# A change to a kernel

A Trainium2 kernel in Tile for eight cores. Each change is traced through the code before it is run; then its result is given, and at the end why.

## The inputs

From the reference program:

~~~python
D_MODEL = 2048
BATCH = 1
SEQ = 256
DEPTH = 2
N_EVEN = (DEPTH + 1) // 2
N_ODD = DEPTH // 2
DN_ALPHA = (2.0 * DEPTH) ** 0.25
DN_BETA = (8.0 * DEPTH) ** -0.25
LN_EPS = 1e-5
CS_BLOCK = 128
POOL_WIDTH = D_MODEL // 2
POOL_WINDOWS = (2, 4, 8, 16)
POOL_GROUPS = len(POOL_WINDOWS)
POOL_GROUP_DIM = POOL_WIDTH // POOL_GROUPS
SB_HEADS = 8
SB_HEAD_DIM = (D_MODEL - POOL_WIDTH) // SB_HEADS
SB_WIDTH = SB_HEADS * SB_HEAD_DIM
SB_BLOCK = 128
EVEN_IN = POOL_WIDTH + 3 * SB_WIDTH
EVEN_MIX = POOL_WIDTH + SB_WIDTH
SGU_WIDTH = D_MODEL
SGU_GROUPS = 8
SGU_GROUP_DIM = SGU_WIDTH // SGU_GROUPS
SGU_CHUNK = 128
ODD_IN = 2 * SGU_WIDTH
FFN_DIM = 5632
N_EXPERTS = 8
TOP_K = 2
EXPERT_DIM = 1408
kernel_name = 'hybrid_pool_stickbreak_sgu_moe_deepnorm'
_first_inputs = setup_float32
_narrow_inputs = setup_float32
~~~

The reference program's inputs, by name, type and shape, before any split over the cores:

~~~text
x: bfloat16 [1, 256, 2048]
even_w_in: bfloat16 [1, 2048, 4096]
even_pool_w: bfloat16 [1, 4, 256, 256]
even_pool_scale: bfloat16 [1, 1024]
even_w_out: bfloat16 [1, 2048, 2048]
even_ln1_g: bfloat16 [1, 2048]
even_ln1_b: bfloat16 [1, 2048]
even_ffn_w_gu: bfloat16 [1, 2048, 11264]
even_ffn_w_down: bfloat16 [1, 5632, 2048]
even_ln2_g: bfloat16 [1, 2048]
even_ln2_b: bfloat16 [1, 2048]
odd_w_in: bfloat16 [1, 2048, 4096]
odd_sgu_ln_g: bfloat16 [1, 2048]
odd_sgu_ln_b: bfloat16 [1, 2048]
odd_sgu_w: bfloat16 [1, 8, 128, 128]
odd_sgu_b: bfloat16 [1, 8, 128]
odd_w_out: bfloat16 [1, 2048, 2048]
odd_ln1_g: bfloat16 [1, 2048]
odd_ln1_b: bfloat16 [1, 2048]
odd_router: bfloat16 [1, 2048, 8]
odd_moe_w_gu: bfloat16 [1, 8, 2048, 2816]
odd_moe_w_down: bfloat16 [1, 8, 1408, 2048]
odd_ln2_g: bfloat16 [1, 2048]
odd_ln2_b: bfloat16 [1, 2048]
~~~

## The kernel

This version passes the check below. Parts that the changes do not touch are left out, as marked.

~~~python
import math
import numpy as np
from concourse import mybir
import concourse.bass as bass
BF = mybir.dt.bfloat16
F32 = mybir.dt.float32
I32 = mybir.dt.int32
ACT = mybir.ActivationFunctionType
ALU = mybir.AluOpType
AX = mybir.AxisListType
G8 = [list(range(8))]
ALPHA = 4.0 ** 0.25
EPS = 1e-5
NEG = -30000.0
A8 = ("core_a", "core_b", "hbm")
def input_shard_spec():
    return {
        "even_pool_w": (None, ("core_a", "core_b"), None, "hbm"),
        "even_pool_scale": (None, A8),
        "odd_sgu_ln_g": (None, A8),
        "odd_sgu_ln_b": (None, A8),
        "odd_sgu_w": (None, A8, None, None),
        "odd_sgu_b": (None, A8, None),
        "odd_moe_w_gu": (None, A8, None, None),
        "odd_moe_w_down": (None, A8, None, None),
    }
# ... lines 27 to 40 left out
def kernel(tc, ins, outs):
    nc = tc.nc
    V, S, P, T = nc.vector, nc.scalar, nc.gpsimd, nc.tensor
# ... lines 44 to 58 left out
    def WA(name, n, off):
        return wa.tile([128, 16, n], BF, name=name, offset=off)
    def WB(name):
        return wb.tile([128, 2048], BF, name=name, tag="wb")
    SYNC, NOSYNC = mybir.DependencyClass.Sync, mybir.DependencyClass.NoSync
    def after(i, j, cls=NOSYNC):
        tc.add_manual_dep(i.ins, j.ins.name, mybir.DependencyInfo(cls, mybir.DependencyReason.DATA), reason="order")
    chain, pend = [], []
    DEPTH = 3.1
    hold = {"md"}
    def wload(us, out, in_, key=None):
        pend.append((us, out, in_, key))
# ... lines 71 to 89 left out
    def loads(us, ev=None):
        while us > 0 and pend and pend[0][3] not in hold:
            u = emit(ev)
            us -= u
            if u:
                ev = None
    def need(key):
        while any(p[3] == key for p in pend):
            emit()
# ... lines 99 to 118 left out
    band = cpool.tile([128, 2, 256], BF, name="band")
    nc.sync.dma_start(out=band[:], in_=band_d[bass.ds(pid, 1)].rearrange("a p h t -> (a p) h t"))
    poolw = cpool.tile([128, 2, 128], BF, name="poolw")
    nc.sync.dma_start(out=poolw[:], in_=ins["even_pool_w"][0, 0].rearrange("(j p) d -> p j d", p=128))
    prow = cpool.tile([1, 128], BF, name="prow")
    nc.sync.dma_start(out=prow[0:1, :], in_=ins["even_pool_scale"][0:1, :])
    ident = cpool.tile([128, 128], BF, name="ident")
    sel = cpool.tile([128, 16], BF, name="sel")
    trile = cpool.tile([128, 128], BF, name="trile")
    trilt = cpool.tile([128, 128], BF, name="trilt")
    ones_b = cpool.tile([128, 128], BF, name="ones_b")
    tri_ge = cpool.tile([128, 128], F32, name="tri_ge")
    ones = cpool.tile([128, 128], F32, name="ones")
    amask = ap_.tile([128, 384], F32, name="amask", tag="recv0")
    meanm = cpool.tile([128, 128], F32, name="meanm")
    iota = cpool.tile([128, 256], F32, name="iota")
    id32 = cpool.tile([128, 32], F32, name="id32")
    cboth = cpool.tile([128, 2], F32, name="cboth")
    V.memset(ones_b[:], 1.0)
    P.affine_select(out=ident[:], in_=ones_b[:], pattern=[[-1, 128]], compare_op=ALU.is_equal, fill=0.0, base=0, channel_multiplier=1)
# ... lines 139 to 144 left out
        P.affine_select(out=amask[:, o:o + 128], in_=amask[:, o:o + 128], pattern=[[1, 128]], compare_op=ALU.is_gt, fill=NEG, base=0, channel_multiplier=-1)
    P.affine_select(out=tri_ge[:], in_=ones[:], pattern=[[-1, 128]], compare_op=ALU.is_ge, fill=0.0, base=0, channel_multiplier=1)
    P.tensor_copy(out=id32[:], in_=ident[:, 0:32])
    P.affine_select(out=trile[:], in_=ones_b[:], pattern=[[1, 128]], compare_op=ALU.is_ge, fill=0.0, base=0, channel_multiplier=-1)
    P.affine_select(out=trilt[:], in_=ones_b[:], pattern=[[1, 128]], compare_op=ALU.is_gt, fill=0.0, base=0, channel_multiplier=-1)
# ... lines 150 to 153 left out
    vrow1 = cpool.tile([32, 128], BF, name="vrow1")
    vrow2 = cpool.tile([96, 128], BF, name="vrow2")
    lnk = ("even_ln1", "even_ln2", "odd_ln1", "odd_ln2")
    brow = ap_.tile([128, 256], BF, name="brow", tag="brow")
    brz = ap_.tile([128, 512], BF, name="brz", tag="brz")
# ... lines 159 to 168 left out
    FJ = [(o, slice(64 if o == 256 else 0, 128)) for o in (0, 128, 256, 320, 448, 576)]
    lazy = {}
    def lz(key, mk, idx):
        def f():
            if key not in lazy:
                lazy[key] = mk()
            return idx(lazy[key])
        return f
# ... lines 177 to 182 left out
    oh = cpool.tile([128, 8], F32, name="oh")
    wload(.1, oh[:], oh_d[bass.ds(pid, 1)].rearrange("a p e -> (a p) e"), "sm")
    rw = cpool.tile([128, 16, 8], BF, name="rw")
    mkrw = lambda: ap_.tile([16, 1024], BF, name="rwr", tag="hc1")
    wload(.1, lz("rwr", mkrw, lambda t: t[:]), ins["odd_router"][0].rearrange("(c p) e -> c (p e)", p=128), "sm")
    sg = cpool.tile([128, 256], BF, name="sg")
    sb_ = cpool.tile([128, 256], BF, name="sb_")
    wload(.2, sg[:], ins["odd_sgu_ln_g"][0:1, :].broadcast_to([128, 256]), "sm")
    wload(.2, sb_[:], ins["odd_sgu_ln_b"][0:1, :].broadcast_to([128, 256]), "sm")
    sbs2 = cpool.tile([1, 2, 128], BF, name="sbs2")
    for j in range(2):
        wload(.1, sbs2[:, j, :], ins["odd_sgu_b"][0, 0:1, :], "sm")
    sw = cpool.tile([128, 128], BF, name="sw")
    wload(.2, sw[:], ins["odd_sgu_w"][0, 0], "sm")
    mkbl = lambda: ap_.tile([8, 768], BF, name="bl", tag="oneg")
# ... lines 198 to 204 left out
    def wodo_load(j):
        wload(1.59, lz(f"wodo{j}", lambda j=j: WB(f"wodo{j}"), lambda t: t[:]), ins["odd_w_out"][0, bass.ds(pid * 256 + j * 128, 128), :], f"odo{j}")
    wodo_load(0)
    MG = [(0, 256, 45056, 53248), (256, 256, 61440, 69632), (512, 256, 0, 8192), (1024, 384, 77824, 32768), (768, 256, 16384, 24576)]
# ... lines 209 to 216 left out
    MJ = [(f0, f0 // 128 + k, k) for f0, n, _, _ in MG for k in range(n // 128)]
# ... lines 218 to 232 left out
    def evac(out, in_):
        flip[0] ^= 1
        if flip[0]:
            return V.tensor_copy(out=out, in_=in_)
        return S.activation(out, in_, ACT.Copy)
    epst = cpool.tile([128, 1], F32, name="epst")
    V.memset(epst[:], EPS)
    nhalf = cpool.tile([128, 1], F32, name="nhalf")
    V.memset(nhalf[:], -0.5)
    one_c = cpool.tile([128, 1], F32, name="one_c")
    V.memset(one_c[:], 1.0)
    one1 = cpool.tile([1, 1], F32, name="one1")
    V.memset(one1[:], 1.0)
    LNEXP, SILU, GELU = "natural_log_exp_and_others", "silu_and_others", "gelu_apprx_tanh_and_others"
    def preload(name, prev=None, sync=None):
        i = S.preload_act_table_set(name)
        if prev is not None:
            after(i, prev)
        if sync is not None:
            after(i, sync, SYNC)
        return i
    def ready_after(cc, rdy):
        if rdy is not None:
            for sg_ in cc.barrier_signals:
                tc.add_manual_dep(sg_, rdy.ins.name, mybir.DependencyInfo(NOSYNC, mybir.DependencyReason.DATA), reason="order")
    def exchange(h, dst, src, rdy=None, **kw):
        with tc.collective(replica_groups=G8, shared_outs=[dst], sems=1, stream=f"s{h}") as cc:
            ready_after(cc, rdy)
            cc.remote_dma_broadcast_einops(dst, src, remote_sem=cc.sems[0], **kw)
            trig = cc.last_trigger
            cc.wait_inc(cc.sems[0], 16, acquire=[dst])
        return trig
    def rs(h, part, recv, rdy=None):
        return exchange(h, recv, part, rdy, rearrange="R (S a) f -> S (R a) f", sizes={"a": 16})
    def ag(h, dst, src, rdy=None):
        return exchange(h, dst, src, rdy, repeat="R p f -> S p R f")
    def bc_tok(ap):
        return ap.unsqueeze(1).broadcast_to([128, 16, 16])
    def bc_ch(ap):
        return ap.unsqueeze(2).broadcast_to([128, 16, 16])
    def bc2(ap, n):
        return ap.unsqueeze(1).broadcast_to([128, 16, n])
    def stats(xr, sq, nm, n, wide=False, st=None):
        if st is None:
            st = ap_.tile([128, 4 * n if wide else 2 * n], F32, name=f"st{nm}", tag=f"st{nm[1:]}w" if wide else f"st{nm[1:]}")
        for s_, t in enumerate((xr, sq)):
            if wide:
                o = st[:].rearrange("p (s h b a) -> p s h b a", s=2, b=2, a=16)[:, s_, :, 0, :]
                V.tensor_reduce(out=o, in_=t.rearrange("p c (h a) -> p h a c", a=16), axis=AX.X, op=ALU.add)
            else:
                V.tensor_reduce(out=st[:, s_ * n:(s_ + 1) * n], in_=t.rearrange("p c a -> p a c"), axis=AX.X, op=ALU.add)
        return st
    pstz = {}
    def colstats(st, xr, nm, n, dep=None, wide=False, add=None, pre=None):
        pst = psm.tile([128, n + 4], F32, name=f"pst{nm}", tag="sm")
        pstz[nm] = pst
        rows = 128 if wide else n
        if wide:
            H = n // 16
# ... lines 292 to 310 left out
        k = ap_.tile([128, 8], F32, name=f"ks{nm}", tag=f"ks{nm[1:]}")
# ... lines 312 to 320 left out
    def run(gen):
        while True:
            try:
                next(gen)
            except StopIteration as e:
                return e.value
    class Norm:
        def __init__(self, nm, lk, own_in, own_out):
            self.nm, self.lk, self.own_in, self.own = nm, lk, own_in, own_out
            self.hall = [None, None]
            self.hook = None
            self.mid = None
            self.gk, self.bk = vt[:, 32 * lk:32 * lk + 16], vt[:, 32 * lk + 16:32 * lk + 32]
        def front(self, h, recv, wide=False):
            nm = f"{self.nm}{h}"
            xr = ap_.tile([128, 16, 16], F32, name=f"xr{nm}", tag=f"xr{h}")
            sq = ap_.tile([128, 16, 16], F32, name=f"sq{nm}", tag=f"sq{h}")
            px = psm.tile([128, 16, 16], F32, name=f"px{nm}", tag="sm")
# ... lines 339 to 347 left out
        def replicate(self, h, rc):
            return self.repl2(h, self.repl1(h, rc))
        def repl1(self, h, rc):
            dg = ap_.tile([16, 16], F32, name=f"dg{self.nm}{h}", tag=f"dg{h}")
            V.tensor_scalar(out=dg[:], in0=id32[0:16, 0:16], scalar1=rc, scalar2=None, op0=ALU.mult)
            return dg
        def repl2(self, h, dg):
            pr = psm.tile([128, 16], F32, name=f"pr{self.nm}{h}", tag="sm")
            T.matmul(pr[:], lhsT=ones[0:16, :], rhs=dg[:], start=True, stop=True)
            return pr
        def dmajor(self, h, recv, quota, dep=None):
# ... lines 359 to 361 left out
            hall = ap_.tile([128, 8, 16, 16], BF, name=f"hall{nm}{h}", tag=f"hall{h}")
# ... lines 363 to 372 left out
            obf = ap_.tile([128, 16, 16], BF, name=f"obf{nm}{h}", tag=f"obf{h}")
# ... lines 374 to 384 left out
        def routed(self, h, recv, quota, dep=None, rdy=None):
# ... lines 386 to 389 left out
            def opn():
                all_ = ap_.tile([128, 2064], BF, name=f"htm{nm}{h}", tag=f"hall{h}")
                cm = tc.collective(replica_groups=G8, shared_outs=[all_[:]], sems=1, stream=f"s{h}")
                return all_, cm, cm.__enter__()
            k, rc, ve = yield from colstats(st, xr[:], f"{nm}{h}", 16, dep, True, pre=(lambda: cx.append(opn())) if h else None)
            xb = ap_.tile([128, 4, 2, 2, 16], BF, name=f"xb{nm}{h}", tag=f"obf{h}")
# ... lines 396 to 402 left out
            pl = psm.tile([16, 8], F32, name=f"pl{h}", tag="sm")
            for c in range(16):
                T.matmul(pl[:], lhsT=xb[:, c // 4, c % 2, c // 2 % 2, :], rhs=rw[:, c, :], start=c == 0, stop=c == 15)
            pf = psm.tile([128, 256], F32, name=f"pf{nm}{h}", tag="sm")
# ... lines 407 to 409 left out
            tm = ap_.tile([128, 256], BF, name=f"tm{nm}{h}", tag=f"m{h}")
            lg = ap_.tile([16, 40], F32, name=f"lg{h}")
# ... lines 412 to 423 left out
            gt = ap_.tile([16, 8], F32, name=f"gt8{h}")
# ... lines 425 to 447 left out
    xT = [ap_.tile([128, 16, 128], BF, name=f"xT{h}", tag=f"hc{h}") for h in range(2)]
    for h, xt in enumerate((xt0, xt1)):
        for b in range(2):
            pt = pbig.tile([128, 8, 128], BF, name=f"pt{h}{b}", tag="big")
# ... lines 452 to 456 left out
    qk = ap_.tile([128, 2, 256], BF, name="qk", tag="u0")
    pqs = [[(psm if j else pmm).tile([128, 128], F32, name=f"pq{j}{h}", tag="sm" if j else "mm") for h in range(2)] for j in range(2)]
# ... lines 459 to 466 left out
    zz = psm.tile([128, 384], F32, name="zz", tag="sm")
    T.matmul(zz[:, 0:256], lhsT=qk[:, 1, 0:128], rhs=qk[:, 0, :], start=True, stop=True)
    T.matmul(zz[:, 256:384], lhsT=qk[:, 1, 128:256], rhs=qk[:, 0, 128:256], start=True, stop=True)
    zs = ap_.tile([128, 384], F32, name="zs", tag="g0")
    V.scalar_tensor_tensor(out=zs[:], in0=zz[:], scalar=1.0 / math.sqrt(128.0), in1=amask, op0=ALU.mult, op1=ALU.add)
    sp = ap_.tile([128, 384], F32, name="sp", tag="g1")
    ex = ap_.tile([128, 384], F32, name="ex", tag="oneg")
    S.activation(ex[:], zs[:], ACT.Abs)
    S.activation(ex[:], ex[:], ACT.Exp, scale=-1.0)
    S.activation(ex[:], ex[:], ACT.Ln, bias=one_c[:])
    pvs = [pbig.tile([128, 128], F32, name=f"pv{h}", tag="big") for h in range(2)]
    for c in range(16):
        w = wqk[c // 4][:, c % 4, :]
        for h in range(2):
            T.matmul(pvs[h][:], lhsT=xT[h][:, c, :], rhs=w[:, 256:384], start=c == 0, stop=c == 15)
    V.scalar_tensor_tensor(out=sp[:], in0=zs[:], scalar=0.0, in1=ex[:], op0=ALU.max, op1=ALU.add)
    pp = ap_.tile([128, 2, 256], BF, name="pp", tag="u1")
    ppp = [pbig.tile([128, 256], F32, name=f"ppp{h}", tag="big") for h in range(2)]
    def pool_proj(b, h):
        for c in range(8):
            T.matmul(ppp[h][:], lhsT=xT[h][:, b * 8 + c, :], rhs=wp[b][:, c, :], start=b + c == 0, stop=b + c == 8)
    pool_proj(0, 0)
    ss = psm.tile([128, 384], F32, name="ss", tag="sm")
# ... lines 490 to 493 left out
    vv = ap_.tile([128, 2, 128], BF, name="vv", tag="x1")
    for h in range(2):
        V.tensor_copy(out=vv[:, h, :], in_=pvs[h][:])
    V.tensor_tensor(out=zs[:], in0=zs[:], in1=ss[:], op=ALU.subtract)
    aa = ap_.tile([128, 384], BF, name="aa", tag="x0")
    ilast = S.activation(aa[:], zs[:], ACT.Exp)
    pool_proj(0, 1)
    pool_proj(1, 0)
    pool_proj(1, 1)
    psc = psm.tile([128, 2], BF, name="psc", tag="sm")
    T.transpose(psc[:, 0:1], prow[0:1, :], ident[0:1, 0:1])
    sc = cpool.tile([128, 1], F32, name="sc")
    V.tensor_copy(out=sc[:], in_=psc[:, 0:1])
    mixT = ap_.tile([128, 2, 256], BF, name="mixT", tag="m1")
    pov = pmm.tile([128, 256], F32, name="pov", tag="mm")
# ... lines 509 to 514 left out
    dT = ap_.tile([128, 2, 256], BF, name="dT", tag="m0")
    for j in range(2):
        pd = psm.tile([128, 256], F32, name=f"pd{j}", tag="sm")
# ... lines 518 to 524 left out
    own = ap_.tile([128, 2, 16, 16], F32, name="own")
    for h in range(2):
        P.tensor_copy(out=own[:, h], in_=xT[h][:, :, bass.ds(ppid * 16, 16)])
    py = pmm.tile([128, 256], F32, name="py", tag="mm")
    for j in range(2):
        T.matmul(py[:], lhsT=poolw[:, j, :], rhs=dT[:, j, :], start=j == 0, stop=j == 1)
    vt = cpool.tile([128, 128], F32, name="vt")
    vtb = cpool.tile([128, 16, 16], BF, name="vtb")
    def vecs(a, n, row):
        pvt = psm.tile([128, n], BF, name=f"pvt{a}", tag="sm")
        T.transpose(pvt[:], row[:], ident[0:n, 0:n])
        V.tensor_copy(out=vt[:, a:a + n], in_=pvt[:])
    V.tensor_scalar(out=mixT[:, 1, :], in0=py[:], scalar1=sc[:], scalar2=None, op0=ALU.mult)
    rst, sent = {}, {}
    def out_proj(h, lhs_list, rhs_list, nm, quota, hook=None, mid=None, act=False):
        part = ap_.tile([128, 2064], BF, name=f"part{nm}{h}", tag=f"part{h}")
        n = len(lhs_list)
        pb = [pbig.tile([128, 512], F32, name=f"pb{nm}{h}{q}", tag="big") for q in range(4)]
# ... lines 543 to 555 left out
        recv = ap_.tile([128, 2048], BF, name=f"recv{nm}{h}", tag=f"recv{h}")
# ... lines 557 to 564 left out
    ownB = ap_.tile([128, 2, 16, 16], F32, name="ownB")
# ... lines 566 to 571 left out
    def warm(n, mm=False, rhs=None, sm=False):
        pw_ = (psm if sm else pmm if mm else pbig).tile([128, 512], F32, name="pwarm", tag="sm" if sm else "mm" if mm else "big")
        for _ in range(n):
            T.matmul(pw_[:], lhsT=ident, rhs=lazy["wodd0"][:, 0:512] if rhs is None else rhs, start=True, stop=True)
    def nx(g, n=1):
        for _ in range(n):
            next(g)
# ... lines 579 to 588 left out
    actT = ap_.tile([128, 11, 256], BF, name="actT", tag="actT")
    def gu(h, j, hook=None, mid=None, split=False):
        o, ps = FJ[j]
        pg = pmm.tile([128, 2, 128], F32, name=f"pgf{h}{j}", tag="mm")
        sl = ap_.tile([128, 128], F32, name=f"slf{h}{j}", tag=f"u{j % 2}")
# ... lines 594 to 609 left out
        def post():
            V.tensor_tensor(out=actT[ps, j, h * 128:(h + 1) * 128], in0=sl[ps, :], in1=up, op=ALU.mult)
            return isl
        return post if split else post()
    def fdown(h, hook=None, mid=None):
        need("fd")
        return out_proj(h, [actT[ps, j, h * 128:(h + 1) * 128] for j, (_, ps) in enumerate(FJ)], [lazy[f"fd{j}"][ps] for j, (_, ps) in enumerate(FJ)], "b", (7.1, 4.7)[h], hook, mid)
    def wou(c):
        return lazy[f"wodd{c // 4}"][:, (c % 4) * 512:(c % 4) * 512 + 512]
    pus, vgs, balls, uTs, evg = {}, {}, {}, {}, {}
    def sgu_copy(h, qs=range(4), hc=None):
        hc = hc or ap_.tile([128, 16, 128], BF, name=f"hc{h}", tag=f"hc{h}")
        for q in qs:
            o = hc[:, 4 * q:4 * q + 4].rearrange("p c (r a) -> p c r a", a=16)
            i = nb.hall[h][:, :, 4 * q:4 * q + 4].rearrange("p r c a -> p c r a")
            if h and q > 1:
                S.activation(o, i, ACT.Copy)
            else:
                V.tensor_copy(out=o, in_=i)
        return hc
    def sgu_u(h, j):
        if j == 0:
            pus[h] = pmm.tile([128, 2, 128], F32, name=f"pu{h}", tag="mm")
        for c in range(16):
            T.matmul(pus[h][:, j, :], lhsT=wou(c)[:, j * 128:(j + 1) * 128], rhs=nb.hall[h][:, :, c, :], start=c == 0, stop=c == 15)
        if j == 1:
            uTs[h] = ap_.tile([128, 2, 128], F32, name=f"uT{h}", tag=f"u{h}")
            i = S.activation(uTs[h][:], pus[h][:], ACT.Gelu_apprx_tanh)
            after(i, pre)
            return i
    def sgu_v(h, hc):
        pvv = pmm.tile([128, 256], F32, name=f"pvv{h}", tag="mm")
        for c in range(16):
            T.matmul(pvv[:], lhsT=hc[:, c, :], rhs=wou(c)[:, 256:512], start=c == 0, stop=c == 15)
        vg = ap_.tile([128, 256], F32, name=f"vg{h}", tag=f"g{h}")
        evg[h] = S.activation(vg[:], pvv[:], ACT.Gelu_apprx_tanh)
        after(evg[h], pre)
        vgs[h] = vg
    def sgu_v2(h, rdy=None):
        vg = vgs[h]
        bst = ap_.tile([128, 6], F32, name=f"bst{h}")
        ib = V.bn_stats(out=bst[:], in_=vg[:])
        ball = ap_.tile([128, 8, 6], F32, name=f"ball{h}")
        ibs = ag(h, ball[:], bst[:], rdy)
        loads((3.9, 1.1)[h], ib if h else evg[h])
        P.tensor_tensor(out=vg[:], in0=vg[:], in1=sg[:], op=ALU.mult)
        balls[h] = ball
        return ibs
    mvs = {}
    def sgu_mixa(h):
        ball = balls[h]
        vg = vgs[h]
        mv = ap_.tile([128, 2], F32, name=f"mv{h}")
        V.bn_aggr(out=mv[:], in_=ball[:].rearrange("p r f -> p (r f)"))
        rst2 = ap_.tile([128, 2], F32, name=f"rst2{h}")
        V.tensor_scalar(out=rst2[:, 0:1], in0=mv[:, 1:2], scalar1=EPS, scalar2=None, op0=ALU.add)
        ip = P.tensor_tensor(out=rst2[:, 0:1], in0=rst2[:, 0:1], in1=nhalf[:], op=ALU.pow)
        V.tensor_scalar(out=rst2[:, 1:2], in0=mv[:, 0:1], scalar1=-1.0, scalar2=None, op0=ALU.mult)
        mvs[h] = vg, rst2
        return ip
    def sgu_mixv(h):
        vg, rst2 = mvs[h]
        d = ap_.tile([128, 256], F32, name=f"cc{h}", tag=f"m{h}")
        V.scalar_tensor_tensor(out=d[:], in0=sg[:], scalar=rst2[:, 1:2], in1=vg[:], op0=ALU.mult, op1=ALU.add)
        vln = ap_.tile([128, 256], BF, name=f"vln{h}", tag=f"vln{h}")
        V.scalar_tensor_tensor(out=vln[:], in0=d[:], scalar=rst2[:, 0:1], in1=sb_[:], op0=ALU.mult, op1=ALU.add)
        return vln
    def sgu_mixp(h, vln):
        pm = psm.tile([128, 2, 128], F32, name=f"pm{h}", tag="sm")
        T.matmul(pm[:], lhsT=ones_b[0:1, :], rhs=sbs2[:].rearrange("p j t -> p (j t)"), start=True, stop=False)
        for j in range(2):
            T.matmul(pm[:, j, :], lhsT=vln[:, j * 128:(j + 1) * 128], rhs=wT[:], start=False, stop=j == 1)
        return pm
    def sgu_mixc(h, pm):
        uT = uTs[h]
        mx = ap_.tile([128, 2, 128], BF, name=f"mx{h}", tag=f"x{h}")
        V.tensor_tensor(out=mx[:], in0=pm[:], in1=uT[:], op=ALU.mult)
        return mx
    def sgu_out(h, mx, hook=None, mid=None, act=False):
        return out_proj(h, [mx[:, j, :] for j in range(2)], [lazy["wodo0"], lazy["wodo1"]], "c", (0.8, 9.5)[h], hook, mid, act)
# ... lines 690 to 695 left out
    s84 = ap_.tile([8, 256], BF, name="s84", tag="m1")
    s8, s4 = s84[:, 0:128], s84[0:4, 128:256]
    P.tensor_copy(out=s8.rearrange("p (r a) -> p r a", r=8), in_=ident[0:8, 0:8].unsqueeze(2).broadcast_to([8, 8, 16]))
    for h in range(2):
        P.tensor_copy(out=s4[:, h * 64:h * 64 + 64].rearrange("p (r a) -> p r a", r=4), in_=ident[0:4, 0:4].unsqueeze(2).broadcast_to([4, 4, 16]))
# ... lines 701 to 703 left out
    P.tensor_copy(out=vtb[:], in_=bc_ch(vt[:, 80:96]))
# ... lines 705 to 715 left out
    cnt0 = ap_.tile([128, 1], F32, name="cntz")
    gates = []
    R = {}
    def route(h):
        htm = nn.hall[h]
        jk = ap_.tile([128, 8], F32, name=f"jk{h}")
        gt = ap_.tile([128, 1], F32, name=f"gt{h}")
        V.tensor_tensor(out=jk[:], in0=htm[:, 2048:2064].bitcast(F32), in1=oh[:], op=ALU.mult)
        V.tensor_reduce(out=gt[:], in_=jk[:], axis=AX.X, op=ALU.add)
        mkb = ap_.tile([128, 1], BF, name=f"mkb{h}")
        mk = ap_.tile([128, 1], F32, name=f"mk{h}")
        V.tensor_scalar(out=mkb[:], in0=gt[:], scalar1=0.0, scalar2=None, op0=ALU.is_gt)
        V.tensor_scalar(out=mk[:], in0=gt[:], scalar1=0.0, scalar2=None, op0=ALU.is_gt)
        R["mk", h] = (htm, gt, mkb, mk)
    def route2(h):
        htm, gt, mkb, mk = R["mk", h]
        pp_ = psm.tile([128, 2], F32, name=f"ppos{h}", tag="sm")
        T.matmul(pp_[:, 0:1], lhsT=trilt, rhs=mkb[:], start=True, stop=True)
        T.matmul(pp_[:, 1:2], lhsT=ones_b, rhs=mkb[:], start=True, stop=True)
        R["pp", h] = pp_
    def route3(h):
        htm, gt, mkb, mk = R["mk", h]
        pp_ = R["pp", h]
        pos = ap_.tile([128, 2], F32, name=f"pos{h}")
        V.tensor_copy(out=pos[:], in_=pp_[:])
        cnt = ap_.tile([1, 4], I32, name=f"cnt{h}")
        cn = ap_.tile([1, 1], I32, name=f"cn{h}")
        V.tensor_scalar(out=cn[:], in0=pos[0:1, 1:2], scalar1=48.0, scalar2=None, op0=ALU.max)
        R["cn", h] = cn
        onel = ap_.tile([128, 128], BF, name=f"onel{h}", tag=f"x{h}")
# ... lines 746 to 750 left out
        else:
            c2 = ap_.tile([1, 1], F32, name="c2")
# ... lines 753 to 759 left out
    def mid0():
        sgu_v(0, hc)
        sgu_v2(0)
# ... lines 763 to 765 left out
    pw = psm.tile([128, 128], BF, name="pw", tag="sm")
    T.transpose(pw[:], sw[:], ident)
    wT = ap_.tile([128, 128], BF, name="wT")
# ... lines 769 to 773 left out
    pbr = pmm.tile([128, 256], F32, name="pbr", tag="mm")
    T.matmul(pbr[:], lhsT=s8, rhs=lazy["bl"][:, 0:256], start=True, stop=True)
    S.activation(brow[:], pbr[:], ACT.Copy)
    pbz = pmm.tile([128, 512], F32, name="pbz", tag="mm")
# ... lines 778 to 780 left out
    actT = ap_.tile([128, 11, 256], BF, name="actT2", tag="actT")
# ... lines 782 to 787 left out
    prw = psm.tile([128, 8, 16], BF, name="prw", tag="sm")
# ... lines 789 to 799 left out
    pbw = psm.tile([16, 8], F32, name="pbw", tag="sm")
# ... lines 801 to 805 left out
    bw = cpool.tile([16, 8], F32, name="bw")
# ... lines 807 to 822 left out
    pgm = [pmm.tile([128, 2, 128], F32, name=f"pgm{j}", tag="mm") for j in range(2)]
    sls = [ap_.tile([128, 128], F32, name=f"slm{j}") for j in range(2)]
# ... lines 825 to 833 left out
    def gather(h):
        htm, gt, mk, pos, cnt, onel = R[h]
        hg = ap_.tile([128, 16, 128], BF, name=f"hg{h}", tag=f"hc{h}")
        regs, wide = {}, {}
        def load(nm, eng):
            n = eng.value_load(R["cn", h][0:1, 0:1], min_val=48, max_val=128)
            if nm != "V":
                regs[nm] = eng.shape_register(h)
                eng.move_shape([regs[nm]], [[(1, n)]])
            if nm != "T":
                wide[nm] = eng.shape_register(3 + h)
                eng.move_shape([wide[nm]], [[(1, n), (128, 4)]])
        load("S", S)
        load("V", V)
        for q in range(4):
            pgt = pbig.tile([128, 4, 128], F32, name=f"pgt{h}{q}", tag="big")
            for k in range(4):
                c = q * 4 + k
                T.matmul(pgt[:, k, :], lhsT=htm[:, c * 128:(c + 1) * 128], rhs=onel[:], start=True, stop=True)
            o = hg[:, q * 4:q * 4 + 4, :]
            if (q == 3 if h else q % 2):
                V.tensor_copy(out=o.shape_from_register(wide["V"]), in_=pgt[:].shape_from_register(wide["V"]))
            else:
                S.activation(o.shape_from_register(wide["S"]), pgt[:].shape_from_register(wide["S"]), ACT.Copy)
        load("T", T)
        R["hg", h], R["regs", h] = hg, regs
    def onehots(h):
        htm, gt, mk, pos, cnt, onel = R[h]
        if h == 0:
            V.tensor_scalar(out=oneg[:, 0, :], in0=iota, scalar1=pos[:, 0:1], scalar2=mk[:], op0=ALU.is_equal, op1=ALU.mult)
        else:
            V.tensor_tensor(out=pos[:, 0:1], in0=pos[:, 0:1], in1=cnt0[:], op=ALU.add)
            V.tensor_scalar(out=oneg[:, 1, :], in0=iota, scalar1=pos[:, 0:1], scalar2=mk[:], op0=ALU.is_equal, op1=ALU.mult)
            bregs = {}
            for nm, eng in (("T", T), ("S", S), ("V", V)):
                n = eng.value_load(cnt[0:1, 1:2], min_val=1, max_val=512)
                r0 = eng.shape_register(2)
                eng.move_shape([r0], [[(1, n)]])
                bregs[nm] = r0
            R["bregs"] = bregs
    def onehotsT(h):
        pot = psm.tile([128, 2, 128], BF, name=f"pot{h}", tag="sm")
        for b in range(2):
            T.transpose(pot[:, b, :], oneg[:, h, b * 128:(b + 1) * 128], ident)
        V.tensor_copy(out=ohT[:, :, h, :], in_=pot[:])
    def mgu_mm(h, t):
        f0, j, kk = MJ[t]
        need(f"mgu{f0}")
        pg, hg, regs = pgm[(h + t) % 2], R["hg", h], R["regs", h]
        for u in range(2):
            for c in range(16):
                T.matmul(pg[:, u, :].shape_from_register(regs["T"]), lhsT=lazy[f"mgu{f0}_{u}"][:, c, kk * 128:(kk + 1) * 128],
                         rhs=hg[:, c, :].shape_from_register(regs["T"]), start=c == 0, stop=c == 15)
    def mgu_post(h, t):
        f0, j, kk = MJ[t]
        pg, regs = pgm[(h + t) % 2], R["regs", h]
        sl = sls[(h + t) % 2]
        isl = S.activation(sl[:].shape_from_register(regs["S"]), pg[:, 0, :].shape_from_register(regs["S"]), ACT.Silu)
        after(isl, pre)
        o = actT[:, j, 0:128] if h == 0 else actT[:, j, bass.ds(R["off"], 128)]
        V.tensor_tensor(out=o, in0=sl[:], in1=pg[:, 1, :], op=ALU.mult)
    def mgu_block(h, t):
        mgu_mm(h, t)
        mgu_post(h, t)
    oneg = ap_.tile([128, 2, 256], BF, name="oneg", tag="oneg")
    ohT = ap_.tile([128, 2, 2, 128], BF, name="ohT", tag="ohT")
    gather(0)
    mgu_block(0, 0)
    next(lc0)
    mgu_mm(0, 1)
    next(lc1)
    mgu_post(0, 1)
    next(lc1)
    mgu_mm(0, 2)
    next(lc1)
    mgu_post(0, 2)
    mgu_mm(0, 3)
    next(lc1)
    mgu_post(0, 3)
    mgu_mm(0, 4)
    next(lc1)
    mgu_post(0, 4)
    mgu_block(0, 5)
    next(lc1)
    for t in range(6, 9):
        mgu_block(0, t)
    mgu_mm(0, 9)
    mgu_mm(0, 10)
    route(1)
    mgu_post(0, 9)
    route2(1)
    warm(3, rhs=lazy["mgu0_0"][:, 0:2, :].rearrange("p c f -> p (c f)"))
    route3(1)
    mgu_post(0, 10)
    gather(1)
    mgu_block(1, 0)
    next(lc1)
    onehots(0)
    mgu_block(1, 1)
    next(lc0)
    onehots(1)
    bregs = R["bregs"]
    mgu_block(1, 2)
    next(lc1)
    onehotsT(0)
    mgu_block(1, 3)
    next(lc0)
    onehotsT(1)
    mgu_block(1, 4)
    next(lc1)
    y1 = ap_.tile([128, 2048], BF, name="y1", tag="hall1")
    im = P.memset(y1[:], 0.0)
    for t in range(5, 11):
        mgu_block(1, t)
    y0 = ap_.tile([128, 2048], BF, name="y0", tag="hall0")
    rB, sB, vB = bregs["T"], bregs["S"], bregs["V"]
    parts = [ap_.tile([128, 2064], BF, name=f"partd{h}", tag=f"part{h}") for h in range(2)]
    recvs = [ap_.tile([128, 2048], BF, name=f"recvd{h}", tag=f"recv{h}") for h in range(2)]
    need("md")
    md = [lazy[f"md{j}"] for j in range(11)]
    def down(q, mid=None, late=None):
        cs = slice(q * 512, (q + 1) * 512)
        pd0 = pbig.tile([128, 512], F32, name=f"pd0{q}", tag="big")
        for i in range(11):
            T.matmul(pd0[:], lhsT=actT[:, i, 0:128], rhs=md[i][:, cs], start=i == 0, stop=i == 10)
            if i == 4 and mid:
                mid()
            if i == 9 and late:
                late()
        S.activation(y0[:, cs], pd0[:], ACT.Copy)
        pd1 = pbig.tile([128, 512], F32, name=f"pd1{q}", tag="big")
        for i in range(11):
            T.matmul(pd1[:].shape_from_register(rB), lhsT=actT[:, i, 128:256], rhs=md[i][:, cs].shape_from_register(rB), start=i == 0, stop=i == 10)
        if q < 3:
            V.tensor_copy(out=y1[:, cs].shape_from_register(vB), in_=pd1[:].shape_from_register(vB))
        else:
            S.activation(y1[:, cs].shape_from_register(sB), pd1[:].shape_from_register(sB), ACT.Copy)
    def scatter(q):
        cs = slice(q * 512, (q + 1) * 512)
        for h in range(2):
            pb = (pmm if h else psm).tile([128, 512], F32, name=f"pbs{h}{q}", tag="mm" if h else "sm")
            T.matmul(pb[:], lhsT=ohT[:, 0, h, :], rhs=y0[:, cs], start=True, stop=False)
            T.matmul(pb[:].shape_from_register(rB), lhsT=ohT[:, 1, h, :], rhs=y1[:, cs].shape_from_register(rB), start=False, stop=True)
            if h:
                V.tensor_scalar(out=parts[h][:, cs], in0=pb[:], scalar1=gates[h][:], scalar2=None, op0=ALU.mult)
            else:
                S.activation(parts[h][:, cs], pb[:], ACT.Copy, scale=gates[h][:])
        if q:
            ds = slice((q - 1) * 512 if q == 1 else q * 512, (q + 1) * 512)
            for h in range(2):
                rs(h, parts[h][:, ds], recvs[h][:, ds], im)
    gk = vt[:, 96:112]
    xr = ap_.tile([128, 16, 32], F32, name="xrz", tag="hc0")
    sq = ap_.tile([128, 16, 32], F32, name="sqz", tag="hc1")
    ZG = [(0, 8), (8, 12), (12, 16)]
    sts = []
    def zx(g):
        c0, c1 = ZG[g]
        px = psm.tile([128, c1 - c0, 2, 16], F32, name=f"pxz{g}", tag="sm")
        for h in range(2):
            for c in range(c0, c1):
                T.matmul(px[:, c - c0, h, :], lhsT=recvs[h][:, c * 128:(c + 1) * 128], rhs=sel, start=True, stop=True)
        for h in range(2):
            V.scalar_tensor_tensor(out=xr[:, c0:c1, h * 16:(h + 1) * 16], in0=ownB[:, h, c0:c1], scalar=ALPHA, in1=px[:, :, h, :], op0=ALU.mult, op1=ALU.add)
    xb = ap_.tile([128, 2, 2, 4, 2, 16], BF, name="xbz", tag="actT")
    gkx = ap_.tile([128, 2, 4, 2, 16], BF, name="gkx", tag="gkx")
    grz = ap_.tile([128, 512], BF, name="grz", tag="grz")
    for qq in range(2):
        P.tensor_copy(out=gkx[:, qq].rearrange("p k b a -> p b k a"), in_=gk[:, qq * 8:qq * 8 + 8].rearrange("p (b k) -> p b k", b=2).unsqueeze(3).broadcast_to([128, 2, 4, 16]))
    def zs(g):
        sl = slice(*ZG[g])
        S.activation(sq[:, sl], xr[:, sl], ACT.Square)
        st = ap_.tile([128, 2, 2, 2, 16], F32, name=f"stz{g}", tag=f"z{g}w")
        V.tensor_reduce(out=st[:, 0, :, 0, :], in_=xr[:, sl].rearrange("p c (h a) -> p h a c", a=16), axis=AX.X, op=ALU.add)
        V.tensor_reduce(out=st[:, 1, :, 0, :], in_=sq[:, sl].rearrange("p c (h a) -> p h a c", a=16), axis=AX.X, op=ALU.add)
        V.tensor_copy(out=st[:, :, :, 1, :], in_=st[:, :, :, 0, :])
        sts.append(st)
    def zb(g, eng=V):
        c0, c1 = ZG[g]
        for h in range(2):
            for b in range((c1 - c0) // 4):
                eng.tensor_tensor(out=xb[:, h, c0 // 8, :, b if g == 0 else g - 1, :], in0=xr[:, c0 + 4 * b:c0 + 4 * b + 4, h * 16:(h + 1) * 16],
                                in1=gk[:, c0 + 4 * b:c0 + 4 * b + 4].unsqueeze(2).broadcast_to([128, 4, 16]), op=ALU.mult)
    def flip(dst, src):
        for c in range(4):
            T.matmul(dst[:, c * 128:(c + 1) * 128], lhsT=src[:, c].rearrange("p b a -> p (b a)"), rhs=ident, start=True, stop=True)
    pstl = []
    def zm(g):
        st = sts[g]
        if not g:
            pstl.append(pmm.tile([128, 36], F32, name="pstz", tag="mm"))
        pst = pstl[0]
        for q in range(4):
            h = q // 2
            T.matmul(pst[32 * q:32 * q + 32, 32:34], lhsT=st[:, 0, h].rearrange("p b a -> p (b a)"), rhs=cboth, start=g == 0, stop=False)
            T.matmul(pst[32 * q:32 * q + 32, 34:35], lhsT=st[:, 1, h].rearrange("p b a -> p (b a)"), rhs=cneg, start=False, stop=g == 2)
    def zwarm(n):
        warm(n, rhs=md[0][:, 0:512])
    down(0)
    for q in range(1, 4):
        down(q, lambda: scatter(q - 1), None)
    zx(0)
    scatter(3)
    zs(0)
    zb(0, P)
    zx(1)
    zs(1)
    zm(0)
    pgz = pbig.tile([128, 512], F32, name="pgz", tag="big")
    for q in range(4):
        flip(pgz[32 * q:32 * q + 32], gkx[:, q % 2])
    S.activation(grz[:], pgz[:], ACT.Copy)
    zb(1, P)
    zwarm(5)
    zm(1)
    zx(2)
    zs(2)
    zb(2)
    pf = pbig.tile([128, 512], F32, name="pfz", tag="big")
    for h in range(2):
        flip(pf[64 * h:64 * h + 32], xb[:, h, 0])
    zwarm(3)
    zm(2)
    for h in range(2):
        flip(pf[64 * h + 32:64 * h + 64], xb[:, h, 1])
    pst = pstl[0]
    k = ap_.tile([128, 8], F32, name="kszz", tag="kszz")
    rc = k[:, 5:6]
    e = ap_.tile([128, 512], F32, name="ez", tag="part0")
    tm = ap_.tile([128, 512], BF, name="tmz", tag="m0")
    V.tensor_copy(out=k[:, 0:3], in_=pst[:, 32:35])
    V.scalar_tensor_tensor(out=k[:, 3:4], in0=k[:, 0:1], scalar=k[:, 1:2], in1=epst[:], op0=ALU.mult, op1=ALU.add)
    V.tensor_scalar(out=k[:, 4:5], in0=k[:, 2:3], scalar1=k[:, 3:4], scalar2=EPS, op0=ALU.add, op1=ALU.max)
    P.tensor_tensor(out=rc, in0=k[:, 4:5], in1=nhalf[:], op=ALU.pow)
    V.scalar_tensor_tensor(out=e[:], in0=grz[:], scalar=k[:, 0:1], in1=pf[:], op0=ALU.mult, op1=ALU.add)
    V.scalar_tensor_tensor(out=tm[:], in0=e[:], scalar=rc, in1=brz[:], op0=ALU.mult, op1=ALU.add)
    for h in range(2):
        og = ap_.tile([128, 2048], BF, name=f"og{h}", tag=f"hall{h}")
        with tc.collective(replica_groups=G8, shared_outs=[og[:]], sems=1, stream=f"s{h}") as cc:
            n = 0
            n += cc.remote_dma_broadcast_einops(og[:].rearrange("p (q f) -> p q f", q=4), tm[64 * h:64 * h + 64, :].rearrange_multi_partition("(q a) f -> q a f", q=4), remote_sem=cc.sems[0], repeat="R q a f -> S (R a) q f")
            cc.wait_inc(cc.sems[0], n, acquire=[og[:]])
        (nc.scalar if h else nc.sync).dma_start(out=outs[0][0, h * 128:(h + 1) * 128, :], in_=og[:])
    es.close()
~~~

## The check

Each version is built for the chip and then run in the instruction-level simulator with its race detector on. The run must end, and the outputs must be finite and agree with the reference within bounds. A version can fail by a data race, a semaphore race, a deadlock, NaN or inf, wrong values, a read of memory that it has not written, or a refusal by the build. The simulator fills memory that was never written with NaN and refuses most reads of bytes that still belong to an earlier tile. Tile gives a tile its slot at its first write; tiles of one tag take their slots in the order in which the code first writes them, while other ready work may be reordered; a deadlock over slots is found when the kernel is built.

## Change 1, to the kernel above

~~~diff
--- before.py
+++ after.py
@@ -1034,19 +1034,20 @@
         down(q, lambda: scatter(q - 1), None)
     zx(0)
     scatter(3)
-    zs(0)
-    zb(0, P)
     zx(1)
-    zs(1)
-    zm(0)
     pgz = pbig.tile([128, 512], F32, name="pgz", tag="big")
     for q in range(4):
         flip(pgz[32 * q:32 * q + 32], gkx[:, q % 2])
+    zs(0)
+    zb(0, P)
+    zs(1)
+    zb(1, P)
     S.activation(grz[:], pgz[:], ACT.Copy)
-    zb(1, P)
-    zwarm(5)
+    zwarm(6)
+    zm(0)
+    zwarm(3)
+    zx(2)
     zm(1)
-    zx(2)
     zs(2)
     zb(2)
     pf = pbig.tile([128, 512], F32, name="pfz", tag="big")
~~~

### Trace

1. The diff has one hunk, in the tail after `scatter(3)`.
 - `zx(1)` now directly follows `scatter(3)`: tag `sm` (`pxz1`), `xr` chunks 8-12.
 - `pgz` and its four `flip` calls move ahead of `zs(0)`: tag `big`.
 - `zs(0)`, `zb(0, P)`, `zs(1)`, `zb(1, P)` follow: `sq`, `xb`, tags `z0w` and `z1w`.
 - `zwarm(5)` becomes `zwarm(6)`, then `zm(0)`, then a new `zwarm(3)`: one more `pwarm` in `big`, and `pstz` in `mm`.
 - `zx(2)` comes before `zm(1)`; `zs(2)` and `zb(2)` stay after.

2. Does any moved call read a Python value not yet made? `zm(g)` takes `st = sts[g]`, and `zs` appends. The calls run zs(0), zs(1), zm(0), zx(2), zm(1), zs(2), zm(2). At zm(0) the list holds two entries, at zm(1) two, at zm(2) three, and index g is always group g. `pstl` gets its tile in zm(0), before zm(1) uses it. The indices hold.

3. Are the data of each group written before they are read? Group 0 is chunks 0-8, group 1 is 8-12, group 2 is 12-16. `zx(0)` stays ahead of `scatter(3)`; `zx(1)` is ahead of `zs(1)` and `zb(1, P)`; `zx(2)` is ahead of `zs(2)` and `zb(2)`. For received bytes, `scatter(1)` exchanges columns 0-1024, `scatter(2)` 1024-1536, `scatter(3)` 1536-2048. `zx(1)` reads columns 1024-1536 and `zx(2)` reads 1536-2048; both remain after `scatter(3)`, whose exchange holds `cc.wait_inc(cc.sems[0], 16, acquire=[dst])`. No wait is removed or moved across a reader.

4. Does the moved `pgz` flip read `gkx` early? `gkx` is filled by `P.tensor_copy(out=gkx[:, qq]...` for qq 0 and 1, before `down(0)`. Each flip takes 32 columns of `gkx` as lhsT and writes 32 partitions at 32q; q = 0 and 2 use half 0, q = 1 and 3 half 1. All 512 columns of each quadrant are written by c = 0..3 before `S.activation(grz[:], pgz[:], ACT.Copy)`. Each start flag clears bits and not data, as the Trainium skill's PSUM page states, so finished columns survive.

5. Does the split statistics sum in `pstz` break? In zm(0), per quadrant q, the matmul into columns 32:34 starts the group and clears that bank's bits over 32 partitions; column 34 then has its bit clear and is overwritten, bit set. zm(1) adds to all three columns; zm(2) adds again. A start by another matmul in the same bank and quadrant would spoil it. Between zm(0) and zm(1) now stand `zwarm(3)` (tag `big`) and `zx(2)` (tag `sm`). `pstz` has tag `mm` and is live until `V.tensor_copy(out=k[:, 0:3], in_=pst[:, 32:35])`, so those tiles lie in other banks. The sum order over g is unchanged.

6. Can the extra `pwarm` starve the `big` slots? First writes in order are pgz, pwarm(6), pwarm(3), pf, pwarm(3). The pool's count is in a left-out part, but the `pvs` pair shows that it holds at least two: both `pvs` are being filled in the same loop over `c`. A `pwarm` has no reader, so it is released by its own matmuls. `pgz` is released by the ACT copy, which follows two Squares on `xr`; these need only zx(0) and zx(1), already issued ahead on PE. Nothing on that path waits for a later `pwarm`. No cycle appears.

7. Do `sm` slots change order? The sequence stays pxz0, pbs03, pxz1, pxz2. Each is freed by its own reader on V or ACT, none of which depends on a later tile. `mm` also keeps pbs13, then pstz.

8. Are the reordered engine accesses legal? `zb(1, P)` reads `xr` and `gk` and writes `xb`, all SBUF. It fills `xb[:, h, 1, :, 0, :]`; `zb(2)` on V fills index 1 there; zb(0) fills half 0. These are disjoint, and all precede the flips into `pf`. `sq` slices are disjoint by group, and the st tags are distinct. First writes to `xr`, `sq` and `xb` still come from zx(0), zs(0) and zb(0), after the old tenants' last uses in code order.

9. Does warming read dead bytes? `rhs=md[0][:, 0:512]` is also read by the unchanged later `zwarm(3)`, with no new tenant of that weight tile in between, so the earlier reads see live data.

10. The riskiest new access is zm(1)'s accumulation after `zwarm(3)` and `zx(2)`; the allocation under `tag="mm"` closes it. Everything else is a reordering that keeps each producer before its consumer, so a pass is forecast, with the unprinted slot counts as the remaining doubt.

Verdict before the run: it passes the check (chance of passing: 93 in 100).

### Result

The version passed the check.

## Why change 1 passed

A near version read memory that it had not written, or went out of bounds:

~~~text
concourse.bass_interp.WorkerFailure: Worker process crashed during simulation: 1 (exit code 1), 2 (exit code 1), 3 (exit code 1), 4 (exit code 1), 5 (exit code 1), 6 (exit code 1), 7 (exit code 1), 8 (exit code 1)
Worker 1 raised RuntimeError: Attempt to read data for sbuf tensor xbz_2828 (id: 227) accessed memory that's potentially conflicting with
- actT2_1330 (line 781, id: 138)
(The other workers' errors are in this exception's `raised`, and on stderr.)
~~~

From that version to this one:

~~~diff
--- before.py
+++ after.py
@@ -1050,4 +1050,5 @@
     zm(1)
     zs(2)
+    zb(2)
     pf = pbig.tile([128, 512], F32, name="pfz", tag="big")
     for h in range(2):
~~~

The easiest place to break was the third slice of `xb`. `xbz` carries `tag="actT"`, so its slot held `actT2` earlier. `xb` has two halves (third index `c0 // 8`): `zb(0, P)` fills the first with b = 0 and 1, `zb(1, P)` fills index 0 of the second, and `zb(2)`, with `b if g == 0 else g - 1` giving 1, fills index 1 of the second.

The `flip` into `pf[64 * h + 32:64 * h + 64]` uses `xb[:, h, 1]` as lhsT, reading indices 0 and 1 together. The line that keeps this right is `zb(2)` after `zs(2)`, ahead of `pf`.

The near version lacks exactly that call. Its bytes for chunks 12 to 16 were never written under the name `xbz`, so they still counted as the earlier tile's. The message says so: a read of `xbz_2828` conflicts with `actT2_1330`. It does not name the reading instruction; the second-half `flip` is the likely one, since the first half is written whole by `zb(0, P)`.

The rule comes from the check and the message: the simulator refuses most reads of bytes of an earlier tile before the new tile writes them.

The other moves keep `zx`, `zs`, `zb` and `zm` of each group in order, and `pstz` keeps its own PSUM slot while the warm matmuls run.

On a chip. No chip run of this version is shown, and a pass in the simulator leaves that open.

The trace in hindsight. The forecast was right. Step 8 decided it: "`zb(2)` on V fills index 1 there", all ahead of the flips into `pf`, which is the write the near version lacks. Step 10 instead ranked the accumulation in `pstz` as the riskiest access; the near run shows the `xb` coverage as a real one.

No step's conclusion is false, but step 4 miscounts: 32 columns of `gkx` are the lhsT of one matmul, and each `flip` call takes 128 columns in four matmuls. Steps 6 and 7 rested on slot counts in left-out lines, and step 6 inferred at least two `big` slots from `pvs`; the pass settles that this order builds without a slot deadlock. Step 4's order of flips and bits and step 5's sum agree with the PSUM page and with the finite, matching outputs in the simulator.

To carry over. When calls that each fill part of a tile with a reused tag are reordered, list the index ranges each call writes and check that together they cover every slice the later matmul reads before that read.
